# Two-layer conditioned encoder: gated FFNs, two attentions, pooling and merge

A Trainium2 kernel in Tile, and a series of changes to it. Each change is traced through the code, then its result is given.

The kernel runs six phases, `Ffn`, `Mixer`, `Ffn` for each of two layers, on activations kept feature-major in `x_blocks`. Most fp32 matmul operands are split into `F32R` high and low parts, and `triple` sums three matmuls into a PSUM tile of tag `acc` or `mm`, four slots each. `wchunk` loads a weight chunk on the sync queue, ScalarE rounds the high part and VectorE or GpSimd forms the low part. A software clock `pe` counts issued matmul work; `later` queues tasks and `poll` issues those that are due, so norm steps, attention turns and fillers interleave in program order. Tile supplies the semaphores, and each tag's slots in pools `sb` and `ps` go to tiles in the order of their first writes.

## The inputs

The reference program's inputs, by name, type and shape:

~~~text
x: float32 [1, 512, 1024]
c: float32 [1, 1024]
w_ada: float32 [2, 1024, 9216]
b_ada: float32 [2, 9216]
norm_gain: float32 [2, 3, 1024]
ffn_w_gate: float32 [2, 2, 1024, 2816]
ffn_w_up: float32 [2, 2, 1024, 2816]
ffn_w_down: float32 [2, 2, 2816, 1024]
w_in: float32 [2, 1024, 6664]
qk_gain: float32 [2, 4, 64]
rel_bias: float32 [2, 8, 257]
forget_bias: float32 [2, 8]
w_pool: float32 [2, 4, 128, 128]
pool_scale: float32 [2, 512]
w_branch: float32 [2, 3, 512, 1024]
w_out: float32 [2, 1024, 1024]
~~~

## The kernel

This version passes the check below.

~~~python
import contextlib
import numpy as np
import concourse.bass as bass
import concourse.tile as tile
from concourse import mybir
from concourse.masks import make_identity
F32 = mybir.dt.float32
F32R = mybir.dt.float32r
I32 = mybir.dt.int32
AF = mybir.ActivationFunctionType
ALU = mybir.AluOpType
AX = mybir.AxisListType
P = 128
T = 512
D = 1024
KD = D // P
FF = 2816
KF = FF // P
L = 2
H = 8
HD = 64
NT = T // P
EPS = 1e-6
NEG = -1e30
BIG = 3.0e38
WINDOWS = (2, 4, 8, 16)
FVOFF = (0, 128, 384, 768)
FVLEN = 1280
def encoder_kernel(tc, xT, c, w_ada, b_ada, gains, w_gate, w_up, w_down, w_qkv, w_f, w_ubg,
                   qk_gain, rel, fbias, w_pool, pool_scale, w_branch, w_out, inv_cnt, w_first, out):
    nc = tc.nc
    pools = []
    def open_pool(**kw):
        p = tc.tile_pool(**kw)
        pools.append(p)
        return p.__enter__()
    cp = open_pool(name="consts", bufs=1)
    sb = open_pool(name="sb", bufs=1)
    ps = open_pool(name="ps", bufs=4, space=bass.MemoryType.PSUM)
    dr = open_pool(name="dr", bufs=1, space=bass.MemoryType.DRAM)
    mm = nc.tensor.matmul
    uid = [0]
    def nm(s):
        uid[0] += 1
        return f"{s}_{uid[0]}"
    def st(shape, dt, tag, bufs):
        return sb.tile(shape, dt, tag=tag, bufs=bufs, name=nm(tag))
    def acc(shape=(P, T)):
        return ps.tile(list(shape), F32, tag="acc", bufs=4, name=nm("acc"))
    def mmt(shape=(P, T)):
        return ps.tile(list(shape), F32, tag="mm", bufs=4, name=nm("mm"))
    def blk(tag, dt=F32R):
        bufs = {"xv": 4, "v2": 4, "b": 15}[tag]
        return st([P, 2, T], dt, tag, bufs)
    def t1(cols=T):
        return st([P, cols], F32, "t1", 2)
    def t2(cols=T):
        return st([P, cols], F32, "t2", 3)
    pe = [0.0]
    tasks = []
    polling = [False]
    class Task:
        def __init__(self, due, fn, group=None):
            self.due, self.fn, self.group = due, fn, group
        def run(self):
            fn, self.fn = self.fn, None
            if fn is not None:
                fn()
    def later(delay, fn, group=None):
        t = Task(pe[0] + delay, fn, group)
        tasks.append(t)
        return t
    def poll(everything=False, group=None):
        if polling[0]:
            return
        polling[0] = True
        while True:
            ready = [t for t in tasks if t.fn is None or everything or t.due <= pe[0]
                     or (group is not None and t.group == group)]
            if not ready:
                break
            t = min(ready, key=lambda z: z.due)
            tasks.remove(t)
            t.run()
        polling[0] = False
    def triple(o, lh, ll, rh, rl, start, stop):
        poll()
        mm(o, lh, rh, start=start, stop=False)
        mm(o, lh, rl, start=False, stop=False)
        mm(o, ll, rh, start=False, stop=stop)
        pe[0] += 3.0 * max(o.shape[-1], 256) / T
    x_blocks = []
    for b in range(4):
        xb = blk("xv", F32)
        nc.sync.dma_start(xb, xT[:, 2 * b:2 * b + 2, :])
        x_blocks.append(xb)
    silc = [st([P, D], F32, "b", 15)]
    sil_dram = dr.tile([1, D], F32, name="sil_dram")
    crow = st([1, D], F32, "pta", 2)
    nc.scalar.dma_start(crow, c)
    nc.scalar.activation(crow, crow, AF.Silu)
    nc.scalar.dma_start(sil_dram, crow)
    crows = []
    badac = cp.tile([P, L, 9, KD], F32, name="badac")
    nc.scalar.dma_start(badac, b_ada)
    gainc = cp.tile([P, L, 3, KD], F32, name="gainc")
    nc.scalar.dma_start(gainc, gains)
    qkgc = cp.tile([P, L, 4], F32, name="qkgc")
    nc.scalar.dma_start(qkgc, qk_gain)
    psc = cp.tile([P, L, 4], F32, name="psc")
    nc.scalar.dma_start(psc, pool_scale)
    fbc = cp.tile([H, L], F32, name="fbc")
    nc.scalar.dma_start(fbc, fbias)
    icnt = cp.tile([P, 4, 16], F32, name="icnt")
    nc.scalar.dma_start(icnt, inv_cnt)
    ident = cp.tile([P, P], F32, name="ident")
    make_identity(nc, ident)
    ones = cp.tile([P, P], F32, name="ones")
    nc.vector.memset(ones, 1.0)
    for i in range(2):
        pc = mmt()
        mm(pc, ones[0:1, :], crow[:, i * T:(i + 1) * T], start=True, stop=True)
        crows.append(pc)
    cmask = cp.tile([P, P], F32, name="cmask")
    nc.gpsimd.memset(cmask, 0.0)
    nc.gpsimd.affine_select(cmask, cmask, pattern=[[-1, P]], base=0, channel_multiplier=1,
                            compare_op=ALU.is_ge, fill=NEG)
    qg8 = cp.tile([P, L, 4], F32, name="qg8")
    nc.vector.tensor_scalar(qg8, qkgc, HD ** -0.5, None, op0=ALU.mult)
    hhi = cp.tile([P, KD, T], F32R, name="hhi")
    hlo = cp.tile([P, KD, T], F32R, name="hlo")
    x_dram = dr.tile([4, P, 2 * T], F32, name="x_dram")
    fv_dram = [dr.tile([H, FVLEN], F32, name=f"fv_dram{l}") for l in range(L)]
    modc = cp.tile([P, L, 9, KD], F32, name="modc")
    apre = cp.tile([P, L, 3, KD], F32, name="apre")
    def mod_step(l, j, d, tag="raw"):
        raw = st([P, D], F32, tag, 2 if tag != "raw" else 3)
        nc.sync.dma_start(raw, w_ada[l, j, d])
        m = modc[:, l, j, d:d + 1]
        nc.vector.tensor_tensor_reduce(out=raw, in0=raw, in1=silc[0], scale=1.0, scalar=badac[:, l, j, d:d + 1],
                                       op0=ALU.mult, op1=ALU.add, accum_out=m)
        s, kind = divmod(j, 3)
        if kind == 1:
            g = gainc[:, l, s, d:d + 1]
            nc.vector.scalar_tensor_tensor(apre[:, l, s, d:d + 1], m, 1.0, g, op0=ALU.add, op1=ALU.mult)
        if kind == 2:
            nc.vector.tensor_scalar(m, m, 0.5, None, op0=ALU.mult)
    mod_queue = [(l, j, d) for l in range(L) for j in range(9) for d in range(KD)][16:]
    mod_ptr = [0]
    mod_credit = [0.0]
    def mod_pop():
        if mod_ptr[0] < len(mod_queue):
            mod_step(*mod_queue[mod_ptr[0]])
            mod_ptr[0] += 1
    def mod_need(l, j):
        while mod_ptr[0] < min(len(mod_queue), (l * 9 + j + 1) * 8 - 16):
            mod_pop()
    MOD_RATE = 0.8
    in_ffn = [True]
    lo_share = [0, 0]
    gate = {}
    quiet = [0]
    @contextlib.contextmanager
    def behind(engine):
        if engine in gate:
            with tc.issue_after(gate[engine]):
                yield
        else:
            yield
    def wchunk(src, shape, side=True, spare=None, lo_eng=None):
        if lo_eng is None:
            lo_share[1] += 1
            lo_eng = nc.gpsimd if lo_share[0] and lo_share[1] % lo_share[0] == 0 else nc.vector
        if quiet[0] > 0:
            quiet[0] -= 1
            if quiet[0] == 0:
                gate.clear()
        elif side and in_ffn[0]:
            mod_credit[0] += MOD_RATE
            while mod_credit[0] >= 1.0:
                mod_credit[0] -= 1.0
                mod_pop()
        raw = st([P] + list(shape), F32, "raw", 3)
        nc.sync.dma_start(raw, src)
        if spare == "ptb":
            both = st([P, 2] + list(shape), F32R, "ptb", 2)
            hi, lo = both[:, 0], both[:, 1]
        elif spare == "pta":
            hi = st([P] + list(shape), F32R, "pta", 2)
            lo = st([P] + list(shape), F32R, "pta", 2)
        else:
            hi = st([P] + list(shape), F32R, "whi", 3)
            lo = st([P] + list(shape), F32R, "wlo", 3)
        with behind("scalar"):
            nc.scalar.copy(hi, raw)
        with behind("vector"):
            lo_eng.tensor_tensor(lo, raw, hi.bitcast(F32), op=ALU.subtract)
        return hi, lo
    def rsqrt(v, n):
        jt = st([P, n], I32, "nt_j", 2)
        nc.vector.tensor_scalar(jt, v.bitcast(I32), -0.5, 1597463007.0, op0=ALU.mult, op1=ALU.add)
        y = jt.bitcast(F32)
        for _ in range(3):
            q = st([P, n], F32, "nt_q", 1)
            u = st([P, n], F32, "nt_u", 1)
            z = st([P, n], F32, "nt_z", 2)
            nc.vector.tensor_tensor(q, y, y, op=ALU.mult)
            nc.vector.scalar_tensor_tensor(u, q, -0.5, v, op0=ALU.mult, op1=ALU.mult)
            nc.vector.scalar_tensor_tensor(z, u, 1.5, y, op0=ALU.add, op1=ALU.mult)
            y = z
        return y
    def xd(d):
        return x_blocks[d // 2][:, d % 2, :]
    HALF = T // 2
    class Norm:
        def __init__(self, l, s, xtag):
            self.l, self.s, self.xtag = l, s, xtag
            self.ssum = st([P, T], F32, "ssum", 1)
            self.xa = [None] * 4
            self.work = [None, None]
            self.state = [0, 0]
        def sq(self, d, hs):
            cols = slice(0, T) if hs is None else slice(hs * HALF, (hs + 1) * HALF)
            x = xd(d)[:, cols]
            n = cols.stop - cols.start
            if d == 0:
                nc.scalar.activation(self.ssum[:, cols], x, AF.Square)
            elif d < KD - 1:
                q = t1(T)[:, :n]
                nc.scalar.activation(q, x, AF.Square)
                nc.gpsimd.tensor_tensor(self.ssum[:, cols], self.ssum[:, cols], q, op=ALU.add)
            else:
                self.work[hs] = st([P, 3 * HALF], F32, "strip", 2)
                w = self.work[hs][:, :HALF]
                nc.scalar.activation(w, x, AF.Square)
                nc.vector.tensor_tensor(w, w, self.ssum[:, cols], op=ALU.add)
            if d % 2 == 0 and self.xa[d // 2] is None:
                self.xa[d // 2] = blk(self.xtag, F32)
            nc.scalar.activation(self.xa[d // 2][:, d % 2, cols], x, AF.Identity, scale=apre[:, self.l, self.s, d:d + 1])
        def front(self, hs, bank):
            if self.state[hs] > 0:
                return
            self.state[hs] = 1
            w = self.work[hs]
            pv = bank((P, 2))
            for t in range(2):
                mm(pv[:, t:t + 1], w[:, t * P:(t + 1) * P], ones[:, 0:1], start=True, stop=True)
            v = st([P, 2], F32, "nt_v", 2)
            nc.vector.tensor_scalar(v, pv, 1.0 / D, EPS, op0=ALU.mult, op1=ALU.add)
            r = rsqrt(v, 2)
            for t in range(2):
                nc.vector.tensor_scalar(w[:, HALF + t * P:HALF + (t + 1) * P], ident, r[:, t:t + 1], None, op0=ALU.mult)
        def back(self, hs, bank):
            if self.state[hs] > 1:
                return
            self.front(hs, bank)
            self.state[hs] = 2
            w = self.work[hs]
            rb = bank((P, HALF))
            mm(rb, ones, w[:, HALF:2 * HALF], start=True, stop=True)
            rbs = w[:, 2 * HALF:3 * HALF]
            nc.scalar.copy(rbs, rb)
            cols = slice(hs * HALF, (hs + 1) * HALF)
            for d in range(KD):
                b = modc[:, self.l, 3 * self.s, d:d + 1]
                t = self.xa[d // 2][:, d % 2, cols]
                if d in ON_DVE:
                    nc.vector.tensor_tensor(t, rb, t, op=ALU.mult)
                else:
                    nc.gpsimd.tensor_tensor(t, rbs, t, op=ALU.mult)
                hi = hhi[:, d, cols]
                a_ins = nc.scalar.activation(hi, t, AF.Identity, bias=b)
                v_ins = nc.vector.scalar_tensor_tensor(hlo[:, d, cols], t, b, hi.bitcast(F32),
                                                       op0=ALU.add, op1=ALU.subtract)
            gate["scalar"], gate["vector"] = a_ins.ins, v_ins.ins
    def split_to(hi, lo, src):
        nc.scalar.copy(hi, src)
        nc.vector.tensor_tensor(lo, src, hi.bitcast(F32), op=ALU.subtract)
    def k_outer(chunk_src, nch, lhs_rhs, before_last=None):
        if before_last is None:
            parts, nheld = [(None, slice(0, T), [acc() for _ in range(4)])], 2
        else:
            parts = [(hs, slice(hs * HALF, (hs + 1) * HALF), [b((P, HALF)) for _ in range(4)])
                     for hs, b in enumerate((mmt, acc))]
            nheld = 3
        def go(part, j, chunks):
            _, cols, accs = part
            for c, hi, lo in chunks:
                for kk in range(2):
                    a, b, x, y = lhs_rhs(hi[:, kk, :], lo[:, kk, :], 2 * c + kk, j)
                    triple(accs[j], a, b, x[:, cols], y[:, cols], start=(c == 0 and kk == 0),
                           stop=(c == nch - 1 and kk == 1))
        held = []
        for c in range(nch):
            if before_last is not None:
                quiet[0] = 2
            hi, lo = wchunk(chunk_src(c), (2, T))
            if c < nch - nheld:
                for part in parts:
                    for j in range(4):
                        go(part, j, [(c, hi, lo)])
            else:
                held.append((c, hi, lo))
        if before_last is not None:
            quiet[0] = 8
            before_last()
        for part in parts:
            for j in range(4):
                go(part, j, held[:-2])
            for j in range(4):
                go(part, j, held[-2:])
                yield j, part[0], part[2][j]
    def residual_tail(d, hs, acc_j, gate, nxt):
        cols = slice(0, T) if hs is None else slice(hs * HALF, (hs + 1) * HALF)
        x = xd(d)[:, cols]
        nc.vector.scalar_tensor_tensor(x, acc_j, gate, x, op0=ALU.mult, op1=ALU.add)
        if nxt is not None:
            nxt.norm.sq(d, hs)
            if d == KD - 1 and hs == 0:
                later(FRONT, lambda: nxt.norm.front(0, mmt))
                later(BACK, lambda: nxt.norm.back(0, mmt))
    FRONT, BACK, FRONT1, BACK1 = 8, 22, 16, 28
    ON_DVE = (0, 3, 6)
    class Ffn:
        def __init__(self, l, s):
            self.l, self.s, self.ms = l, s, 2 * s
            self.norm = None
        def gate_up(self, which, n, **kw):
            return wchunk((w_gate, w_up)[which][self.l, self.s, n], (KD, P), **kw)
        def prefetch(self, xtag):
            mod_need(self.l, 3 * self.ms + 1)
            self.norm = Norm(self.l, self.ms, xtag)
        def prefetch_weights(self):
            self.pre = [self.gate_up(0, 0, spare="ptb"), self.gate_up(1, 0, spare="ptb"), self.gate_up(0, 1, spare="pta")]
        def unit(self, o, w, cols=slice(0, T), ks=range(KD)):
            for k in ks:
                triple(o[:, cols], w[0][:, k, :], w[1][:, k, :], hhi[:, k, cols], hlo[:, k, cols],
                       k == 0, k == KD - 1)
        def act(self, n, pg, pu):
            sg = t1(T)
            nc.scalar.activation(sg, pg, AF.Silu)
            pr = t2(T)
            nc.vector.tensor_tensor(pr, pu, sg, op=ALU.mult)
            a = blk("b")
            split_to(a[:, 0, :], a[:, 1, :], pr)
            return a
        def run(self, nxt):
            l, s, ms = self.l, self.s, self.ms
            in_ffn[0] = True
            for part, (f0, nf) in enumerate(((0, 12), (12, 10))):
                acts = []
                n = 0
                if part == 0 and self.norm is None:
                    acts = self.start()
                    n = 3
                elif part == 0:
                    g0, u0, g1 = self.pre
                    pg, pu, pg1 = mmt(), mmt(), mmt()
                    for hs in range(2):
                        self.norm.back(hs, acc if hs else mmt)
                        cols = slice(hs * HALF, (hs + 1) * HALF)
                        if hs == 0:
                            later(FRONT1, lambda: self.norm.front(1, acc))
                            later(BACK1, lambda: self.norm.back(1, acc))
                        for k in range(KD):
                            self.unit(pg, g0, cols, (k,))
                            self.unit(pu, u0, cols, (k,))
                        self.unit(pg1, g1, cols)
                    u1 = self.gate_up(1, 1)
                    acts.append(self.act(0, pg, pu))
                    pu1 = mmt()
                    self.unit(pu1, u1)
                    acts.append(self.act(1, pg1, pu1))
                    n = 2
                while n < nf:
                    g = self.gate_up(0, f0 + n)
                    u = self.gate_up(1, f0 + n)
                    pg, pu = mmt(), mmt()
                    self.unit(pg, g)
                    self.unit(pu, u)
                    acts.append(self.act(n, pg, pu))
                    n += 1
                mod_need(l, 3 * ms + 2)
                for c0 in (0, T):
                    def src(c):
                        r0 = (f0 + 2 * c) * P
                        return w_down[l, s, r0:r0 + 2 * P, c0:c0 + T].rearrange("(k p) c -> p k c", p=P)
                    def ops(hi, lo, kt, j):
                        return (hi[:, j * P:(j + 1) * P], lo[:, j * P:(j + 1) * P],
                                acts[kt][:, 0, :], acts[kt][:, 1, :])
                    last = part == 1
                    if last and c0 == 0 and nxt is not None:
                        nxt.prefetch("v2")
                    split = last and c0 > 0
                    hook = None
                    if split:
                        hook = nxt.prefetch_weights if nxt is not None else (lambda: None)
                    for j, hs, o in k_outer(src, nf // 2, ops, hook):
                        d = c0 // P + j
                        residual_tail(d, hs, o, modc[:, l, 3 * ms + 2, d:d + 1], nxt if last else None)
                        if last and nxt is None:
                            cols = slice(0, T) if hs is None else slice(hs * HALF, (hs + 1) * HALF)
                            nc.sync.dma_start(out[:, d, cols], xd(d)[:, cols])
        def start(self):
            l = self.l
            ssum = st([P, T], F32, "ssum", 1)
            for d in range(KD):
                if d == 0:
                    nc.scalar.activation(ssum, xd(0), AF.Square)
                else:
                    sq = (t1 if d % 2 else t2)(T)
                    nc.scalar.activation(sq, xd(d), AF.Square)
                    nc.vector.tensor_tensor(ssum, ssum, sq, op=ALU.add)
            pv = mmt((P, NT))
            for t in range(NT):
                mm(pv[:, t:t + 1], ssum[:, t * P:(t + 1) * P], ones[:, 0:1], start=True, stop=True)
            for i in range(2):
                nc.scalar.copy(silc[0][:, i * T:(i + 1) * T], crows[i])
            v = st([P, NT], F32, "nt_v4", 1)
            nc.vector.tensor_scalar(v, pv, 1.0 / D, EPS, op0=ALU.mult, op1=ALU.add)
            r = rsqrt(v, NT)
            dg = st([P, NT, P], F32, "ssum", 1)
            for t in range(NT):
                if t % 2:
                    nc.scalar.activation(dg[:, t, :], ident, AF.Copy, scale=r[:, t:t + 1])
                else:
                    gate["vector"] = nc.vector.tensor_scalar(dg[:, t, :], ident, r[:, t:t + 1], None, op0=ALU.mult).ins
            rb = mmt()
            mm(rb, ones, dg.rearrange("p a b -> p (a b)"), start=True, stop=True)
            pgs = [(acc(), acc()), (acc(), acc()), (mmt(), mmt())]
            def h(d):
                with behind("vector"):
                    for j in range(2):
                        mod_step(l, j, d, ("ptb", "pta")[j])
                t = t1(T)
                nc.vector.tensor_tensor(t, rb, xd(d), op=ALU.mult)
                a, b = apre[:, l, 0, d:d + 1], modc[:, l, 0, d:d + 1]
                nc.scalar.activation(hhi[:, d, :], t, AF.Identity, scale=a, bias=b)
                nc.scalar.activation(t, t, AF.Identity, scale=a, bias=b)
                nc.vector.tensor_tensor(hlo[:, d, :], t, hhi[:, d, :].bitcast(F32), op=ALU.subtract)
            def product(d, w):
                for n in range(3):
                    for which in range(2):
                        i = 3 * which + n
                        triple(pgs[n][which], w[0][:, i, :], w[1][:, i, :], hhi[:, d, :], hlo[:, d, :],
                               d == 0, d == KD - 1)
            for d in range(KD):
                h(d)
                product(d, wchunk(w_first[d], (6, P), side=False, lo_eng=nc.gpsimd))
            gate.clear()
            return [self.act(n, *pgs[n]) for n in range(3)]
    def qkv_chunk(l, col, c, **kw):
        return wchunk(w_qkv[l, 2 * c * P:(2 * c + 2) * P, col * T:(col + 1) * T]
                      .rearrange("(k p) c -> p k c", p=P), (2, T), **kw)
    def proj(l, col, evac, pre=None, norm=None):
        accs = [acc() for _ in range(NT)]
        def three(t, k, hi, lo):
            tk = slice(t * P, (t + 1) * P)
            triple2(accs[t], hhi[:, k, tk], hlo[:, k, tk], hi, lo, k == 0, k == KD - 1)
        if norm is not None:
            first = pre[:2]
            for hs in range(2):
                norm.back(hs, mmt)
                if hs == 0:
                    later(FRONT1, lambda: norm.front(1, mmt))
                    later(BACK1, lambda: norm.back(1, mmt))
                for k in range(4):
                    hi, lo = first[k // 2]
                    for t in (2 * hs, 2 * hs + 1):
                        three(t, k, hi[:, k % 2, :], lo[:, k % 2, :])
        else:
            for c in range(2):
                hi, lo = qkv_chunk(l, col, c)
                for kk in range(2):
                    for t in range(NT):
                        three(t, 2 * c + kk, hi[:, kk, :], lo[:, kk, :])
                        yield
        held = [pre[2] if pre else qkv_chunk(l, col, 2), qkv_chunk(l, col, 3)]
        for t in range(NT):
            for c, (hi, lo) in enumerate(held):
                for kk in range(2):
                    three(t, 4 + 2 * c + kk, hi[:, kk, :], lo[:, kk, :])
                    yield
            evac(t, accs[t])
    def triple2(o, lh, ll, rh, rl, start, stop):
        triple(o, lh, ll, rh, rl, start, stop)
    def proj_v(l, col, tag, res):
        vt = [None] * NT
        def evac(t, a):
            b = st([P, H, 2, HD], F32R, tag, 4)
            a3 = a.rearrange("p (h d) -> p h d", h=H)
            for odd in range(2):
                hi, lo = b[:, odd::2, odd, :], b[:, odd::2, 1 - odd, :]
                split_to(hi, lo, a3[:, odd::2, :])
            vt[t] = b
        yield from proj(l, col, evac)
        res.extend(vt)
    def proj_qk(l, col, gcol, is_q, res, pre=None, norm=None):
        lows = []
        qs = []
        def evac(t, a):
            if t == 0:
                qs.extend((st([P, NT, T], F32, "ptb", 2), st([P, NT, H], F32, "qss", 1)))
            qn, ss = qs
            nc.scalar.copy(qn[:, t, :], a)
            sq = t2(T)
            nc.gpsimd.tensor_tensor(sq, qn[:, t, :], qn[:, t, :], op=ALU.mult)
            nc.vector.tensor_reduce(ss[:, t, :], sq.rearrange("p (h d) -> p h d", h=H), axis=AX.X, op=ALU.add)
        yield from proj(l, col, evac, pre, norm)
        qn, ss = qs
        v = st([P, NT * H], F32, "nt_v32", 2)
        nc.vector.tensor_scalar(v, ss.rearrange("p t h -> p (t h)"), 1.0 / HD, EPS, op0=ALU.mult, op1=ALU.add)
        r = rsqrt(v, NT * H)
        for t in range(NT):
            q3 = qn[:, t, :].rearrange("p (h d) -> p h d", h=H)
            eng = nc.vector if t % 2 else nc.gpsimd
            eng.tensor_tensor(q3, q3, r[:, t * H:(t + 1) * H].unsqueeze(2).to_broadcast([P, H, HD]), op=ALU.mult)
        def turn(p):
            pt = mmt()
            for t in range(NT):
                nc.tensor.transpose(pt[:, t * P:(t + 1) * P], qn[:, t, p * P:(p + 1) * P], ident)
            pe[0] += 2.2
            b = blk("b")
            first, second = slice(0, HD), slice(HD, P)
            for odd, (own, other) in enumerate(((first, second), (second, first))):
                dst = b[:, odd, :]
                gc = gcol[own, :]
                nc.scalar.activation(dst[own, :], pt[own, :], AF.Identity, scale=gc)
                low = dst[other, :]
                if is_q:
                    nc.scalar.activation(low, pt[own, :], AF.Identity, scale=gc)
                    if p % 2 == 0 and odd == 0:
                        lows.append(blk("b"))
                    low = lows[p // 2][own, p % 2, :]
                nc.vector.scalar_tensor_tensor(low, pt[own, :], gc, dst[own, :].bitcast(F32),
                                               op0=ALU.mult, op1=ALU.subtract)
            res.append((b, lows[p // 2][:, p % 2, :]) if is_q else b)
        todo = [lambda p=p: turn(p) for p in range(4)]
        turns.append(todo)
        def ready(p):
            if len(todo) >= 4 - p:
                if heads[0] < (Q_GATE if is_q else K_GATE)[p]:
                    later(8, lambda: ready(p))
                else:
                    todo.pop(0)()
        for p in range(4):
            later(TURN + 8 * p, lambda p=p: ready(p))
    turns = []
    heads = [H]
    TURN = 52
    Q_GATE, K_GATE = (2, 2, 4, 4), (6, 6, 8, 8)
    def finish_turns(upto=3):
        for todo in turns:
            while len(todo) >= 4 - upto:
                todo.pop(0)()
    def forget(l):
        raw = st([P, KD, H], F32, "wf", 1)
        nc.sync.dma_start(raw, w_f[l])
        f2 = st([P, KD, 40], F32R, "ssum", 1)
        nc.gpsimd.memset(f2.bitcast(F32), 0.0)
        split_to(f2[:, :, :H], f2[:, :, 32:32 + H], raw)
        pf = mmt()
        for k in range(KD):
            poll()
            mm(pf[:40, :], f2[:, k, :], hhi[:, k, :], start=(k == 0), stop=False)
            mm(pf[:40, :], f2[:, k, :], hlo[:, k, :], start=False, stop=(k == KD - 1))
            pe[0] += 2.0
        z = t1(T)[:H, :]
        nc.scalar.copy(z, pf[32:32 + H, :])
        nc.vector.scalar_tensor_tensor(z, pf[:H, :], fbc[:, l:l + 1], z, op0=ALU.add, op1=ALU.add)
        a = t2(T)[:H, :]
        nc.vector.scalar_tensor_tensor(a, z, -1.0, z, op0=ALU.mult, op1=ALU.min)
        nc.scalar.activation(a, a, AF.Exp)
        nc.vector.tensor_scalar(a, a, 1.0, None, op0=ALU.add)
        nc.scalar.activation(a, a, AF.Ln)
        nc.vector.scalar_tensor_tensor(z, z, 0.0, a, op0=ALU.min, op1=ALU.subtract)
        cum = t2(T)[:H, :]
        nc.vector.tensor_tensor_scan(cum, z, z, 0.0, op0=ALU.add, op1=ALU.bypass)
        fv = st([H, 768], F32, "strip", 2)
        fz = st([H, T], F32, "ssum", 1)
        for i in range(NT):
            n = (i + 1) * P
            o = fv[:, FVOFF[i]:FVOFF[i] + n] if i < 3 else fz
            nc.vector.tensor_scalar(o, cum[:, :n], -1.0, cum[:, i * P:i * P + 1], op0=ALU.mult, op1=ALU.add)
        nc.sync.dma_start(fv_dram[l][:, :768], fv)
        nc.sync.dma_start(fv_dram[l][:, 768:], fz)
        yield
    def strip_a(l, h):
        s = st([P, 768], F32, "strip", 2)
        nc.sync.dma_start(s[:, :T], rel[l, h])
        nc.gpsimd.memset(s[0:64, T - 64:T], NEG)
        return [s[:, T - (i + 1) * P:T] for i in range(NT)]
    def strip_c(l, h):
        s = st([P, 768], F32, "strip", 2)
        nc.sync.dma_start(s, fv_dram[l][h:h + 1, :768].broadcast_to([P, 768]))
        z = st([P, T], F32, "ssum", 1)
        nc.sync.dma_start(z, fv_dram[l][h:h + 1, 768:].broadcast_to([P, T]))
        r = [s[:, FVOFF[i]:FVOFF[i] + (i + 1) * P] for i in range(3)] + [z]
        for i in range(NT):
            dg = r[i][:, i * P:(i + 1) * P]
            nc.gpsimd.tensor_tensor(dg, dg, cmask, op=ALU.add)
        return r
    def attention(qs, ks, vs, strip, ys, filler, budget, group):
        open_pt = {}
        def logits(h, i, strips):
            p, off = divmod(h, 2)
            rows = slice(off * HD, off * HD + HD)
            (q, ql), k = qs[p], ks[p]
            odd = h % 2
            n = (i + 1) * P
            s = mmt()
            mm(s[:, :n], q[:, odd, i * P:(i + 1) * P], k[:, odd, :n], start=True, stop=False)
            mm(s[:, :n], ql[rows, i * P:(i + 1) * P], k[rows, odd, :n], start=False, stop=True)
            lg = t1(T)[:, :n]
            mx = st([P, 1], F32, "mx", 4)
            nc.vector.tensor_tensor_reduce(out=lg, in0=s[:, :n], in1=strips[i], scale=-1.0, scalar=BIG,
                                           op0=ALU.add, op1=ALU.min, accum_out=mx)
            pr = t2(T)[:, :n]
            sm = st([P, 1], F32, "sm", 4)
            nc.scalar.activation(pr, lg, AF.Exp, bias=mx, scale=-1.0, accum_out=sm)
            rs = st([P, 1], F32, "rs", 4)
            nc.vector.reciprocal(rs, sm)
            nc.vector.tensor_scalar(pr, pr, rs, None, op0=ALU.mult)
            pe[0] += 0.5 * (i + 1.5)
            later(LAG_T, lambda: turn(h, i, pr), group)
        def turn(h, i, pr):
            half, c = divmod(i, 2)
            nj = 2 * half + 2
            if c == 0:
                open_pt[h] = st([P, 2, nj, 256], F32R, "ptb" if half else "pta", 2)
            pt = open_pt[h]
            tp = mmt()
            for j in range(i + 1):
                nc.tensor.transpose(tp[:, j * P:(j + 1) * P], pr[:, j * P:(j + 1) * P], ident)
            tv = tp[:, :(i + 1) * P].rearrange("p (j q) -> p j q", q=P)
            dh = pt[:, 0, :i + 1, c * P:(c + 1) * P]
            dl = pt[:, 1, :i + 1, c * P:(c + 1) * P]
            nc.scalar.copy(dh, tv)
            nc.vector.tensor_tensor(dl, tv, dh.bitcast(F32), op=ALU.subtract)
            pe[0] += 0.55 * (i + 1)
            if c == 1:
                later(LAG_V, lambda: weigh(h, half, pt), group)
        def weigh(h, half, pt):
            p, off = divmod(h, 2)
            rows = slice(off * HD, off * HD + HD)
            other = slice(HD - off * HD, 2 * HD - off * HD)
            if off == 0 and half == 0:
                ys.append(blk("b"))
            y = ys[p]
            o = mmt((P, HALF))
            nj = 2 * half + 2
            for j in range(nj):
                q0 = P if j == nj - 1 else 0
                v2 = vs[j][:, h, :, :].rearrange("p a d -> p (a d)")
                mm(o[:, q0:], v2, pt[:, 0, j, q0:], start=(j == 0), stop=False)
                mm(o[:, q0:], v2, pt[:, 1, j, q0:], start=False, stop=(j == nj - 1))
            cols = slice(half * HALF, (half + 1) * HALF)
            yl = t1(T)[:, :HALF]
            nc.scalar.copy(yl[rows, :], o[other, :])
            nc.vector.tensor_tensor(yl[rows, :], o[rows, :], yl[rows, :], op=ALU.add)
            split_to(y[rows, 0, cols], y[rows, 1, cols], yl[rows, :])
            pe[0] += 1.0 * nj
        for h in range(H):
            strips = strip(h)
            if group == "c":
                finish_turns(h // 2)
            for i in range(NT):
                logits(h, i, strips)
                if i == NT - 1:
                    heads[0] = h + 1
                poll()
                goal = pe[0] + budget
                while filler is not None and pe[0] < goal:
                    if next(filler, "end") == "end":
                        filler = None
                poll()
        if filler is not None:
            for _ in filler:
                pass
    LAG_T, LAG_V = 24, 14
    def pool_front(l, g):
        w = WINDOWS[g]
        hi, lo = wchunk(w_ubg[l, g], (KD, P))
        pu = acc()
        for k in range(KD):
            triple(pu, hi[:, k, :], lo[:, k, :], hhi[:, k, :], hlo[:, k, :], k == 0, k == KD - 1)
        u = st([P, T + 16], F32, "pta", 2)
        nc.gpsimd.memset(u[:, :16], 0.0)
        nc.scalar.copy(u[:, 16:], pu)
        cur = u
        step = 1
        while step < w:
            nx = st([P, T + 16], F32, "strip", 2)
            nc.gpsimd.memset(nx[:, :16], 0.0)
            nc.gpsimd.tensor_tensor(nx[:, 16:], cur[:, 16:], cur[:, 16 - step:T + 16 - step], op=ALU.add)
            cur = nx
            step *= 2
        hd = st([P, 16], F32, "hd", 1)
        nc.vector.tensor_tensor(hd, cur[:, 16:32], icnt[:, g, :], op=ALU.mult)
        df = st([P, T], F32, "ssum", 1)
        nc.vector.scalar_tensor_tensor(df[:, 16:], cur[:, 32:], 1.0 / w, u[:, 32:], op0=ALU.mult, op1=ALU.subtract)
        nc.vector.tensor_tensor(df[:, :16], hd, u[:, 16:32], op=ALU.subtract)
        b = st([P, 2, T], F32R, "ptb", 2)
        split_to(b[:, 0, :], b[:, 1, :], df)
        return b
    def pool_back(l, g, b, wp, ys):
        py = acc()
        triple(py, wp[0][:, g, :], wp[1][:, g, :], b[:, 0, :], b[:, 1, :], True, True)
        y = blk("b")
        sc = psc[:, l, g:g + 1]
        nc.scalar.activation(y[:, 0, :], py, AF.Identity, scale=sc)
        nc.vector.scalar_tensor_tensor(y[:, 1, :], py, sc, y[:, 0, :].bitcast(F32), op0=ALU.mult, op1=ALU.subtract)
        ys.append(y)
    def wpool_load(l):
        raw = st([P, 4, P], F32, "t1", 2)
        nc.sync.dma_start(raw, w_pool[l].rearrange("g c e -> c g e"))
        w = st([P, 2, 4, P], F32R, "pta", 2)
        split_to(w[:, 0], w[:, 1], raw)
        return w[:, 0], w[:, 1]
    def merge_units(l, n, ys, put):
        wb = [None]
        gates = {}
        def gate_of(d):
            if d % 2 == 0:
                wb[0] = wchunk(w_branch[l, n, d:d + 2].rearrange("a p k c -> p a k c"), (2, 4, P))
            gh, gl = wchunk(w_ubg[l, 4 + n * KD + d], (KD, P))
            pg = gates[d] = acc()
            for k in range(KD):
                triple(pg, gh[:, k, :], gl[:, k, :], hhi[:, k, :], hlo[:, k, :], k == 0, k == KD - 1)
                yield
        for d in range(KD):
            if d not in gates:
                yield from gate_of(d)
            if n == 0 and d == 0:
                yield from gate_of(1)
            pg = gates[d]
            bh, bl = wb[0]
            th = t1(T)
            nc.scalar.activation(th, pg, AF.Tanh, scale=0.5)
            pb = acc()
            if n == 0 and d == 0:
                poll(group="a")
            for k in range(4):
                triple(pb, bh[:, d % 2, k, :], bl[:, d % 2, k, :], ys[k][:, 0, :], ys[k][:, 1, :], k == 0, k == 3)
                yield
            put(d, pb, th)
    def drain(*gens):
        for it in gens:
            for _ in it:
                pass
    class Mixer:
        def __init__(self, l):
            self.l = l
        def prefetch(self, xtag):
            mod_need(self.l, 5 if self.l + 1 < L else 8)
            self.norm = Norm(self.l, 1, xtag)
        def prefetch_weights(self):
            self.pre = [qkv_chunk(self.l, 0, c, spare=t) for c, t in enumerate(("ptb", "ptb", "pta"))]
        def run(self, nxt):
            l = self.l
            in_ffn[0] = False
            for b in range(4):
                nc.sync.dma_start(x_dram[b], x_blocks[b].rearrange("p a t -> p (a t)"))
            g = qkgc[:, l, :]
            g8 = qg8[:, l, :]
            qa, ka, va, qc, kc, vc = [], [], [], [], [], []
            ya, yb, yc = [], [], []
            drain(proj_qk(l, 0, g8[:, 0:1], True, qa, self.pre, self.norm),
                  proj_qk(l, 1, g[:, 1:2], False, ka), proj_v(l, 2, "xv", va))
            finish_turns()
            turns.clear()
            heads[0] = 0
            def fill_a():
                yield from proj_qk(l, 3, g8[:, 2:3], True, qc)
                yield from proj_qk(l, 4, g[:, 3:4], False, kc)
                yield from proj_v(l, 5, "v2", vc)
                yield from forget(l)
            lo_share[0] = LO_SHARE
            attention(qa, ka, va, lambda h: strip_a(l, h), ya, fill_a(), FILL_A, "a")
            heads[0] = H
            m = []
            def put_a(d, pb, th):
                if d % 2 == 0:
                    m.append(blk("xv", F32))
                nc.vector.scalar_tensor_tensor(m[d // 2][:, d % 2, :], th, 1.0, pb, op0=ALU.add, op1=ALU.mult)
            def put_c(d, pb, th):
                md = m[d // 2][:, d % 2, :]
                tmp = t2(T)
                nc.vector.scalar_tensor_tensor(tmp, th, 1.0, pb, op0=ALU.add, op1=ALU.mult)
                nc.gpsimd.tensor_tensor(md, md, tmp, op=ALU.add)
            mh = []
            def put_b(d, pb, th):
                put_c(d, pb, th)
                b = blk("v2" if d < 4 else "b")
                split_to(b[:, 0, :], b[:, 1, :], m[d // 2][:, d % 2, :])
                mh.append(b)
            ubs = {}
            def fill_c():
                yield from merge_units(l, 0, ya, put_a)
            attention(qc, kc, vc, lambda h: strip_c(l, h), yc, fill_c(), FILL_C, "c")
            finish_turns()
            turns.clear()
            poll(True)
            if l + 1 < L:
                silc[0] = st([P, D], F32, "b", 15)
                nc.sync.dma_start(silc[0], sil_dram.broadcast_to([P, D]))
            lo_share[0] = 0
            wp = wpool_load(l)
            mc = merge_units(l, 2, yc, put_c)
            for gi in range(4):
                b = pool_front(l, gi)
                if gi == 3:
                    poll(True)
                later(46, lambda gi=gi, b=b: pool_back(l, gi, b, wp, yb))
            drain(mc)
            poll(True)
            mb = merge_units(l, 1, yb, put_b)
            drain(mb)
            for b in range(4):
                xb = blk("xv", F32)
                nc.sync.dma_start(xb, x_dram[b].rearrange("p (a t) -> p a t", a=2))
                x_blocks[b] = xb
            mod_need(l, 5)
            for c0 in (0, T):
                def src(c):
                    return w_out[l, 2 * c * P:(2 * c + 2) * P, c0:c0 + T].rearrange("(k p) c -> p k c", p=P)
                def ops(hi, lo, kt, j):
                    return (hi[:, j * P:(j + 1) * P], lo[:, j * P:(j + 1) * P], mh[kt][:, 0, :], mh[kt][:, 1, :])
                if c0 == 0:
                    nxt.prefetch("b")
                for j, hs, o in k_outer(src, 4, ops, nxt.prefetch_weights if c0 else None):
                    d = c0 // P + j
                    residual_tail(d, hs, o, modc[:, l, 5, d:d + 1], nxt)
    FILL_A, FILL_C = 9.5, 9.0
    LO_SHARE = 2
    phases = []
    for l in range(L):
        phases += [Ffn(l, 0), Mixer(l), Ffn(l, 1)]
    for i, ph in enumerate(phases):
        ph.run(phases[i + 1] if i + 1 < len(phases) else None)
    poll(True)
    for p in reversed(pools):
        p.__exit__(None, None, None)
_NAMES = ["xT", "c", "w_ada", "b_ada", "gains", "w_gate", "w_up", "w_down", "w_qkv", "w_f", "w_ubg",
          "qk_gain", "rel", "fbias", "w_pool", "pool_scale", "w_branch", "w_out", "inv_cnt", "w_first"]
def _layout(i):
    a = {k: np.asarray(v) for k, v in i.items()}
    r = {}
    r["xT"] = a["x"][0].T.reshape(KD, P, T).transpose(1, 0, 2)
    r["c"] = a["c"]
    r["w_ada"] = a["w_ada"].transpose(0, 2, 1).reshape(L, 9, KD, P, D)
    r["b_ada"] = a["b_ada"].reshape(L, 9, KD, P).transpose(3, 0, 1, 2)
    r["gains"] = a["norm_gain"].reshape(L, 3, KD, P).transpose(3, 0, 1, 2)
    tiles = lambda w: w.reshape(w.shape[:-2] + (KD, P, w.shape[-1] // P, P))
    r["w_gate"] = tiles(a["ffn_w_gate"]).transpose(0, 1, 4, 3, 2, 5)
    r["w_up"] = tiles(a["ffn_w_up"]).transpose(0, 1, 4, 3, 2, 5)
    r["w_down"] = a["ffn_w_down"]
    w = a["w_in"]
    r["w_qkv"] = np.concatenate([w[:, :, :3 * T], w[:, :, 4 * T:7 * T]], axis=2)
    r["w_f"] = w[:, :, 7 * T:7 * T + H].reshape(L, KD, P, H).transpose(0, 2, 1, 3)
    ubg = np.concatenate([w[:, :, 3 * T:4 * T], w[:, :, 7 * T + H:]], axis=2)
    r["w_ubg"] = tiles(ubg).transpose(0, 3, 2, 1, 4)
    r["qk_gain"] = np.concatenate([a["qk_gain"]] * 2, axis=2).transpose(2, 0, 1)
    dist = np.arange(P)[:, None] + (T - P) - np.arange(T)[None, :]
    r["rel"] = a["rel_bias"][:, :, np.clip(dist, -128, 128) + 128]
    r["fbias"] = a["forget_bias"].T
    r["w_pool"] = a["w_pool"]
    r["pool_scale"] = a["pool_scale"].reshape(L, 4, P).transpose(2, 0, 1)
    r["w_branch"] = a["w_branch"].reshape(L, 3, 4, P, KD, P).transpose(0, 1, 4, 3, 2, 5)
    r["w_out"] = a["w_out"]
    cnt = np.minimum(np.arange(16)[None, :] + 1, np.array(WINDOWS)[:, None])
    r["inv_cnt"] = np.broadcast_to((1.0 / cnt).astype(np.float32), (P, 4, 16))
    first = [a[n][0, 0, :, :3 * P] for n in ("ffn_w_gate", "ffn_w_up")]
    r["w_first"] = np.concatenate(first, axis=1).reshape(KD, P, 6, P)
    return [np.ascontiguousarray(r[n]) for n in _NAMES]
def kernel(**inputs):
    import concourse.bacc as _bacc
    import concourse.tile as _tile
    from concourse import mybir as _mybir
    from concourse.bass_utils import run_bass_kernel_spmd as _run
    nc = _bacc.Bacc("TRN2", target_bir_lowering=False, num_devices=1)
    arrays, args = {}, []
    for name, a in zip(_NAMES, _layout(inputs)):
        arrays[f"in_{name}_dram"] = a
        args.append(nc.dram_tensor(f"in_{name}_dram", a.shape, _mybir.dt.from_np(a.dtype), kind="ExternalInput").ap())
    args.append(nc.dram_tensor("out_0_dram", (P, KD, T), _mybir.dt.from_np(np.dtype("float32")),
                               kind="ExternalOutput").ap())
    with _tile.TileContext(nc) as tc:
        encoder_kernel(tc, *args)
    r = _run(nc, [arrays], core_ids=[0])
    o = r.results[0]["out_0_dram"]
    return np.ascontiguousarray(o.transpose(1, 0, 2).reshape(D, T).T).reshape(1, T, D)
~~~

## The check

Each version is built for the chip and then run in the instruction-level simulator with its race detector on. The run must end, and the outputs must be finite and agree with the reference within bounds. A version can fail by a data race (a PSUM bank conflict among them), a semaphore race, a deadlock, NaN or inf, wrong values, a read of memory that it has not written, or a refusal by the build. The simulator fills memory that was never written with NaN and refuses most reads of bytes that still belong to an earlier tile. Tile gives a tile its slot at its first write; tiles of one tag take their slots in the order in which the code first writes them, while other ready work may be reordered; a deadlock over slots is found when the kernel is built.

## Change 1, to the kernel above

~~~diff
--- before.py
+++ after.py
@@ -320,6 +320,7 @@
                 later(FRONT, lambda: nxt.norm.front(0, mmt))
                 later(BACK, lambda: nxt.norm.back(0, mmt))
     FRONT, BACK, FRONT1, BACK1 = 8, 22, 16, 28
+    FRONT2, BACK2 = 16, 28
     ON_DVE = (0, 3, 6)
     class Ffn:
         def __init__(self, l, s):
@@ -458,14 +459,13 @@
             tk = slice(t * P, (t + 1) * P)
             triple2(accs[t], hhi[:, k, tk], hlo[:, k, tk], hi, lo, k == 0, k == KD - 1)
         if norm is not None:
-            first = pre[:2]
             for hs in range(2):
                 norm.back(hs, mmt)
                 if hs == 0:
-                    later(FRONT1, lambda: norm.front(1, mmt))
-                    later(BACK1, lambda: norm.back(1, mmt))
-                for k in range(4):
-                    hi, lo = first[k // 2]
+                    later(FRONT2, lambda: norm.front(1, mmt))
+                    later(BACK2, lambda: norm.back(1, mmt))
+                for k in range(6):
+                    hi, lo = pre[k // 2]
                     for t in (2 * hs, 2 * hs + 1):
                         three(t, k, hi[:, k % 2, :], lo[:, k % 2, :])
         else:
@@ -475,11 +475,11 @@
                     for t in range(NT):
                         three(t, 2 * c + kk, hi[:, kk, :], lo[:, kk, :])
                         yield
-        held = [pre[2] if pre else qkv_chunk(l, col, 2), qkv_chunk(l, col, 3)]
+        held = [(c, *qkv_chunk(l, col, c)) for c in ((3,) if pre else (2, 3))]
         for t in range(NT):
-            for c, (hi, lo) in enumerate(held):
+            for c, hi, lo in held:
                 for kk in range(2):
-                    three(t, 4 + 2 * c + kk, hi[:, kk, :], lo[:, kk, :])
+                    three(t, 2 * c + kk, hi[:, kk, :], lo[:, kk, :])
                     yield
             evac(t, accs[t])
     def triple2(o, lh, ll, rh, rl, start, stop):
~~~

The change has `proj` with a `norm` multiply all three chunks of `pre` for each half of the rows, with new delays `FRONT2` and `BACK2`, and leaves only chunk 3 in `held`. Two things are to be checked: whether each `accs[t]` receives every `k` exactly once between its start and its stop, and whether `norm.back(1, mmt)` is issued before any read of the second half of `hhi` and `hlo`.

`three` passes `k == 0` as start and `k == KD - 1` as stop, with `KD` equal to 8. With a norm, `for k in range(6)` covers `t` 0 and 1 in the first pass and 2 and 3 in the second, so each `accs[t]` takes `k` 0 to 5 once. `held` then has chunk 3, and `2 * c + kk` gives 6 and 7. Without `pre`, the first loop gives 0 to 3 and chunks 2 and 3 give 4 to 7. Each tile is one 2 KiB bank with one start, one stop and eight values of `k`.

Rows of `t` 2 and 3 are columns 256 to 511, first read in the pass `hs` 1. The first pass issues 12 triples of 3.0, or 36 of `pe`, so `FRONT2` 16 and `BACK2` 28 both come due inside it. `norm.back(hs, mmt)` still stands at the head of the second pass, and `self.state[hs] > 1` stops a repeat. `work[1]` was written by `sq` before the preceding phase's `k_outer` ended. All writes of the second half precede its reads.

Verdict: it passes the check.

Result: the version passed the check.

## Change 2, on top of change 1

~~~diff
--- before.py
+++ after.py
@@ -219,6 +219,7 @@
             self.xa = [None] * 4
             self.work = [None, None]
             self.state = [0, 0]
+            self.pieces = [[], []]
         def sq(self, d, hs):
             cols = slice(0, T) if hs is None else slice(hs * HALF, (hs + 1) * HALF)
             x = xd(d)[:, cols]
@@ -251,6 +252,10 @@
             for t in range(2):
                 nc.vector.tensor_scalar(w[:, HALF + t * P:HALF + (t + 1) * P], ident, r[:, t:t + 1], None, op0=ALU.mult)
         def back(self, hs, bank):
+            self.back_start(hs, bank)
+            while self.pieces[hs]:
+                self.pieces[hs].pop(0)()
+        def back_start(self, hs, bank):
             if self.state[hs] > 1:
                 return
             self.front(hs, bank)
@@ -261,7 +266,7 @@
             rbs = w[:, 2 * HALF:3 * HALF]
             nc.scalar.copy(rbs, rb)
             cols = slice(hs * HALF, (hs + 1) * HALF)
-            for d in range(KD):
+            def piece(d):
                 b = modc[:, self.l, 3 * self.s, d:d + 1]
                 t = self.xa[d // 2][:, d % 2, cols]
                 if d in ON_DVE:
@@ -272,7 +277,10 @@
                 a_ins = nc.scalar.activation(hi, t, AF.Identity, bias=b)
                 v_ins = nc.vector.scalar_tensor_tensor(hlo[:, d, cols], t, b, hi.bitcast(F32),
                                                        op0=ALU.add, op1=ALU.subtract)
-            gate["scalar"], gate["vector"] = a_ins.ins, v_ins.ins
+                gate["scalar"], gate["vector"] = a_ins.ins, v_ins.ins
+            self.pieces[hs] = [lambda d=d: piece(d) for d in range(KD)]
+            for d in range(KD):
+                later(STEP * d, lambda d=d: self.pieces[hs].pop(0)() if len(self.pieces[hs]) == KD - d else None)
     def split_to(hi, lo, src):
         nc.scalar.copy(hi, src)
         nc.vector.tensor_tensor(lo, src, hi.bitcast(F32), op=ALU.subtract)
@@ -318,9 +326,10 @@
             nxt.norm.sq(d, hs)
             if d == KD - 1 and hs == 0:
                 later(FRONT, lambda: nxt.norm.front(0, mmt))
-                later(BACK, lambda: nxt.norm.back(0, mmt))
-    FRONT, BACK, FRONT1, BACK1 = 8, 22, 16, 28
+                later(BACK, lambda: nxt.norm.back_start(0, mmt))
+    FRONT, BACK, FRONT1, BACK1 = 8, 24, 16, 28
     FRONT2, BACK2 = 16, 28
+    STEP = 3
     ON_DVE = (0, 3, 6)
     class Ffn:
         def __init__(self, l, s):
@@ -547,7 +556,7 @@
             later(TURN + 8 * p, lambda p=p: ready(p))
     turns = []
     heads = [H]
-    TURN = 52
+    TURN = 56
     Q_GATE, K_GATE = (2, 2, 4, 4), (6, 6, 8, 8)
     def finish_turns(upto=3):
         for todo in turns:
@@ -677,7 +686,7 @@
         if filler is not None:
             for _ in filler:
                 pass
-    LAG_T, LAG_V = 24, 14
+    LAG_T, LAG_V = 24, 16
     def pool_front(l, g):
         w = WINDOWS[g]
         hi, lo = wchunk(w_ubg[l, g], (KD, P))
~~~

The change splits `Norm.back` into `back_start` and eight pieces spread `STEP` apart, and raises `BACK`, `TURN` and `LAG_V`. Two things are to be checked: whether every piece of a half is issued once before a matmul reads that half of `hhi` and `hlo`, and whether the `ready` tasks run all four turns of each `qn` in time for the later `ptb` tiles to get its slot.

The task of piece `d` pops only when `len(self.pieces[hs]) == KD - d`, so it can issue only piece `d`. `back` empties the list before `unit` or `three` reads that half. Each piece is issued once, in time.

Count `pe` from the start of the first attention. `proj_qk(l, 3, ...)` ends at 125.55, so `TURN` 56 makes `ready(2)` due at 197.55 and `ready(3)` at 205.55. `ready(2)` runs at 197.65 with `heads[0]` 3, under its gate 4, and returns to 205.65. Now `ready(3)` leads, and later retries keep that order. At four heads `ready(3)` pops turn 2; `ready(2)` finds one entry, fewer than `4 - p` = 2, and drops. Turn 3 is left to `finish_turns` in the second attention.

One `ptb` slot stays with that `qn`; column 4's `qn` has the other, its turns needing at least six heads. Head 3's `open_pt` tile waits for either. `weigh(3, 1, pt)` cannot write `o` without it, and `mm` tiles are first written in code order, so every remaining turn's `pt = mmt()` waits behind `o`. The circle is closed.

Verdict: it deadlocks.

Result: the version deadlocked.

~~~text
DeadlockException: Deadlock detected!
Tile strip_880_4578 (needed by I-4579, InstDMACopy from kernel.py::599) is waiting for a slot of tag 'strip' of pool 'sb' (bufs=2); all of that tag's slots are held by strip_777_4215, strip_836_4410.
Tile ptb_775_4208 (needed by I-4213, InstTensorCopy from kernel.py::647) is waiting for a slot of tag 'ptb' of pool 'sb' (bufs=2); all of that tag's slots are held by ptb_640_3714, ptb_749_4106.
Tile whi_1108_5358 (needed by I-5360, InstTensorCopy from kernel.py::195) is waiting for a slot of tag 'whi' of pool 'sb' (bufs=3); all of that tag's slots are held by whi_1062_5200, whi_1065_5206, whi_961_4832.
[cut]
~~~

## Change 3, to the kernel above

~~~diff
--- before.py
+++ after.py
@@ -530,7 +530,7 @@
                 if is_q:
                     nc.scalar.activation(low, pt[own, :], AF.Identity, scale=gc)
                     if p % 2 == 0 and odd == 0:
-                        lows.append(blk("b"))
+                        lows.append(st([P, 2, T], F32R, "ql", 2))
                     low = lows[p // 2][own, p % 2, :]
                 nc.vector.scalar_tensor_tensor(low, pt[own, :], gc, dst[own, :].bitcast(F32),
                                                op0=ALU.mult, op1=ALU.subtract)
@@ -539,7 +539,7 @@
         turns.append(todo)
         def ready(p):
             if len(todo) >= 4 - p:
-                if heads[0] < (Q_GATE if is_q else K_GATE)[p]:
+                if heads[0] < 2 * p + 2:
                     later(8, lambda: ready(p))
                 else:
                     todo.pop(0)()
@@ -719,22 +719,15 @@
         return w[:, 0], w[:, 1]
     def merge_units(l, n, ys, put):
         wb = [None]
-        gates = {}
-        def gate_of(d):
+        for d in range(KD):
             if d % 2 == 0:
                 wb[0] = wchunk(w_branch[l, n, d:d + 2].rearrange("a p k c -> p a k c"), (2, 4, P))
+            bh, bl = wb[0]
             gh, gl = wchunk(w_ubg[l, 4 + n * KD + d], (KD, P))
-            pg = gates[d] = acc()
+            pg = acc()
             for k in range(KD):
                 triple(pg, gh[:, k, :], gl[:, k, :], hhi[:, k, :], hlo[:, k, :], k == 0, k == KD - 1)
                 yield
-        for d in range(KD):
-            if d not in gates:
-                yield from gate_of(d)
-            if n == 0 and d == 0:
-                yield from gate_of(1)
-            pg = gates[d]
-            bh, bl = wb[0]
             th = t1(T)
             nc.scalar.activation(th, pg, AF.Tanh, scale=0.5)
             pb = acc()
@@ -773,8 +766,8 @@
             def fill_a():
                 yield from proj_qk(l, 3, g8[:, 2:3], True, qc)
                 yield from proj_qk(l, 4, g[:, 3:4], False, kc)
+                yield from forget(l)
                 yield from proj_v(l, 5, "v2", vc)
-                yield from forget(l)
             lo_share[0] = LO_SHARE
             attention(qa, ka, va, lambda h: strip_a(l, h), ya, fill_a(), FILL_A, "a")
             heads[0] = H
~~~

The change moves `lows` to a two-buffer tag `ql`, gates all turns on `2 * p + 2` heads, drops the early second gate in `merge_units` and runs `forget` before `proj_v`. Two things are to be checked: whether a new `ql` tile's first write can wait for the old tile's remaining `logits` reads without blocking them, and whether `ready` finishes each `qn` before later `ptb` tiles need its slot.

Two `ql` slots hold the two `lows` of `qa`. Turn 0 of column 3 may run from two heads on, before head 3 is issued, so its `ql` write waits for `logits` of heads 2 and 3. It holds one `mm` slot meanwhile; three others carry those heads, so the wait ends.

Turn 3 of column 3 needs eight heads. Column 4's `qn` is first written during head 3, so the two `qn` tiles hold both `ptb` slots, and head 3's `open_pt` tile gets none. Its `weigh` must write `o` before any later `mm` tile, turn 3's included: a deadlock over slots. It is not reached, because slots are scheduled as the `TileContext` exits, while `encoder_kernel` closes pool `sb` before that.

The pool's size per partition decides. In KiB: `xv` 16, `v2` 16, `b` 60, `t1` 4, `t2` 6, `pta` 8, `ptb` 16, `raw`, `whi` and `wlo` 36, `strip` 6, `ssum` 2, together 170. `ql` adds two of 4, making 178 without the small tags. `hhi` and `hlo` take 32 and the other constants over 3. The Trainium skill's SBUF page leaves about 208 usable; 213 does not fit.

Verdict: the build refuses it.

Result: the version was refused by the build.

~~~text
ValueError: Not enough space for pool "sb" with 179.90625 kb per partition, max_allocated=0 in MemoryType.SB. There was 172.46875 kb per partition left
  Pool allocated at kernel.py:36
  line 882, in kernel: encoder_kernel(tc, *args)
  line 836, in encoder_kernel: p.__exit__(None, None, None)
~~~
